# A change to a kernel

A Trainium2 kernel in raw Bass. Each change is traced through the code before it is run; then its result is given, and at the end why.

## The inputs

From the reference program:

~~~python
D_MODEL = 1024
BATCH = 1
SEQ = 512
DEPTH = 2
N_GROUPS = 4
MIX_WIDTH = D_MODEL
GROUP_WIDTH = MIX_WIDTH // N_GROUPS
HEAD_DIM = 64
GROUP_HEADS = GROUP_WIDTH // HEAD_DIM
Q_BLOCK = 128
MLA_Q_LORA = 192
MLA_KV_LORA = 128
MLA_NOPE_DIM = 64
MLA_ROPE_DIM = 32
MLA_V_DIM = HEAD_DIM
ROPE_THETA = 10000.0
IDX_HEADS = 4
IDX_DIM = 32
DSA_TOPK = 256
NSA_KV_DIM = HEAD_DIM
CMP_LEN = 32
CMP_STRIDE = 16
SEL_LEN = 64
SEL_TOPN = 16
WINDOW = 512
EPS = 1e-6
NEG_INF = -1e30
kernel_name = "hymba_mla_fox_dsa_nsa_adaln"
PROJ_WIDTH = sum(w for _, w in SEGMENTS)
_drawn_inputs = setup_inputs
def setup_inputs(seed: int = 0) -> dict:
    key = jax.random.key(seed)
    ks = jax.random.split(key, 20)
    f32 = jnp.float32
    nrm = lambda k, shape, s: jax.random.normal(k, shape, f32) * s
    D = D_MODEL
    return {
        "x": nrm(ks[0], (BATCH, SEQ, D), 1.0),
        "c": nrm(ks[1], (BATCH, D), 1.0),
        "rms_g": 1.0 + nrm(ks[2], (DEPTH, D), 0.05),
        "w_ada": nrm(ks[3], (DEPTH, D, 3 * D), 0.5 * D ** -0.5),
        "b_ada": nrm(ks[4], (DEPTH, 3 * D), 0.01),
        "w_in": nrm(ks[5], (DEPTH, D, PROJ_WIDTH), D ** -0.5),
        "mla_q_norm": 1.0 + nrm(ks[6], (DEPTH, MLA_Q_LORA), 0.05),
        "mla_w_uq": nrm(ks[7], (DEPTH, MLA_Q_LORA, GROUP_HEADS * (MLA_NOPE_DIM + MLA_ROPE_DIM)), MLA_Q_LORA ** -0.5),
        "mla_kv_norm": 1.0 + nrm(ks[8], (DEPTH, MLA_KV_LORA), 0.05),
        "mla_w_ukv": nrm(ks[9], (DEPTH, MLA_KV_LORA, GROUP_HEADS * (MLA_NOPE_DIM + MLA_V_DIM)), MLA_KV_LORA ** -0.5),
        "fox_b_f": 3.0 + nrm(ks[10], (DEPTH, GROUP_HEADS), 0.5),
        "nsa_cmp_pos": nrm(ks[11], (DEPTH, 2, CMP_LEN, NSA_KV_DIM), 0.1),
        "nsa_cmp_w1": nrm(ks[12], (DEPTH, 2, CMP_LEN * NSA_KV_DIM, NSA_KV_DIM), (CMP_LEN * NSA_KV_DIM) ** -0.5),
        "nsa_cmp_w2": nrm(ks[13], (DEPTH, 2, NSA_KV_DIM, NSA_KV_DIM), NSA_KV_DIM ** -0.5),
        "out_norm_g": 1.0 + nrm(ks[14], (DEPTH, MIX_WIDTH), 0.05),
        "w_out": nrm(ks[15], (DEPTH, MIX_WIDTH, D), MIX_WIDTH ** -0.5),
        "final_g": 1.0 + nrm(ks[16], (D,), 0.05),
    }
def setup_inputs(seed=0):
    import zlib
    import numpy as np
    out = dict(_drawn_inputs(seed))
    spreads = {}
    factors = {'b_ada': 2.789,
     'mla_q_norm': 8.0,
     'mla_kv_norm': 5.253,
     'fox_b_f': 11.797,
     'nsa_cmp_pos': 4.664,
     'out_norm_g': 3.214}
    for name, (base, spread) in spreads.items():
        noise = np.random.default_rng([zlib.crc32(name.encode()), seed]).standard_normal(out[name].shape)
        drawn = base * np.exp(spread * noise) if base else spread * noise
        out[name] = __import__('jax').numpy.asarray(drawn.astype(out[name].dtype))
    for name, factor in factors.items():
        out[name] = (out[name] * factor).astype(out[name].dtype)
    return out
~~~

## The kernel

This version passes the check below. Parts that the changes do not touch are left out, as marked.

~~~python
from contextlib import ExitStack
import numpy as np
import concourse.bass as bass
from concourse import mybir
F32 = mybir.dt.float32
BF16 = mybir.dt.bfloat16
ALU = mybir.AluOpType
ACT = mybir.ActivationFunctionType
AX_X = mybir.AxisListType.X
P = 128
D, SEQ, DEPTH = 1024, 512, 2
KD = D // P
NB = SEQ // P
H, HD = 4, 64
GW = H * HD
Q_LORA, KV_LORA, ROPE = 192, 128, 32
QK_W = HD + ROPE
TOPK = min(256, SEQ // 4)
CMP_LEN, CMP_STRIDE = 32, 16
N_CMP = (SEQ - CMP_LEN) // CMP_STRIDE + 1
NCP = 32
CMP_J = CMP_LEN // 2
LO_ROW = 32
EPS = 1e-6
MASKED = -1e30
TAKEN = -3e38
LOWEST = -2e38
F32R = mybir.dt.float32r
SPLIT = {"A1": (276, "t"), "A2": (128, "c"), "IQ": (128, "c"), "CM": (128, "c"), "FQ": (256, "c"), "FK": (256, "c"),
# ... lines 30 to 37 left out
N_GATE, N_SS = 4, 8
ADA_CHUNKS = 4
# ... lines 40 to 50 left out
STEP_NO = {s: n for n, s in enumerate(STEPS)}
MIXERS = ["mla", "fox", "sel", "win", "dsa"]
UNITS = [(m, i, h) for m in MIXERS for i in range(NB) for h in range(H)]
NUN = len(UNITS)
OUT_COL = {"mla": 0, "fox": GW, "dsa": 2 * GW, "sel": 3 * GW, "win": 3 * GW}
# ... lines 56 to 62 stand in the diff
    def split(c):
        return [("split", c, p) for p in range(PIECES)]
    def proj(name, part=None):
        st = steps_of(name)
# ... lines 67 to 72 left out
    ada_chunks = (N_GATE + N_SS) * ADA_CHUNKS
# ... lines 74 to 76 left out
    for t in range(NUN):
# ... lines 78 to 90 left out
        c = SPLIT_NAMES.index(name) + 1
# ... lines 92 to 97 left out
        last = FILLERS[t // PER_FILL - 1]
        if t >= PER_FILL and last[:2] == "GZ" and n in (1, 2, 4):
            items.append({1: ("sig", int(last[2]), 0), 2: ("sig", int(last[2]), 1), 4: ("silu", int(last[2]))}[n])
        for at, what in ((2, ("kc",)), (4, ("fsplit",)), (6, ("fb", 0)), (8, ("fb", 1)), (10, ("fb", 2)), (12, ("fb", 3)), (CS_AT, ("cs", 0)), (CS_AT + 1, ("cs", 1)), (CS_AT + 2, ("csoft",)), (CS_AT + 5, ("cden",)), (CS_AT + 7, ("cturn",)),
                         (CS_AT + 9, ("cval", 0)), (CS_AT + 11, ("cval", 1)), (22, ("gn", 0)), (70, ("gn", 1)),
                         (78, ("gn", 3))) + tuple((at + i, ("gss", m, i)) for at, m in ((18, 0), (57, 1), (69, 3))
# ... lines 104 to 111 stand in the diff
                    items.append(("adasum", j // ADA_CHUNKS - 1))
            done_chunks = upto
    assert done_chunks == ada_chunks
    items += [("unit", NUN), ("sig", 2, 0), ("sig", 2, 1), ("adasum", N_GATE + N_SS - 1)] + [("yT", k) for k in CT_ORDER[:2]]
    items += [("unit", NUN + 1)] + [("yT", k) for k in CT_ORDER[2:4]] + [("unit", NUN + 2), ("silu", 2)] + [("gss", 2, i) for i in range(NB)]
# ... lines 117 to 140 left out
POS = {u: n for n, u in enumerate(RING_UNITS)}
# ... lines 142 to 144 left out
        return KD * SPLIT[SPLIT_NAMES[n % NSP]][0]
    return {"uq": UQ_W, "ukv": UKV_W, "cmpk": CMPW_W, "cmpv": CMPW_W, "ada": SLOT}[kind]
WIDTHS = [unit_width(u) for u in RING_UNITS]
OFFSETS = [sum(WIDTHS[:n]) for n in range(NR + 1)]
# ... lines 149 to 154 stand in the diff
        out[name] = (at, at + w)
        at += w
    return out, at
PR, PR_W = columns([("b_gate", KD), ("b_next", 2 * KD), ("rms_next", KD), ("out_g", KD), ("q_g", 2), ("kv_g", 1),
                    ("b_f", H), ("pos", 2 * CMP_J), ("w2k", 2 * HD), ("w2v", HD)])
P0, P0_W = columns([("b_first", 2 * KD), ("rms_first", KD), ("fin_g", KD), ("c", KD), ("mean", P), ("one", 1),
                    ("eps", 1), ("late", 1)])
CO, CO_W = columns([("ident", P), ("alibi", H * SEQ), ("mask", SEQ), ("cmpb", NB * H * NCP), ("cos", NB * 16),
                    ("sin", NB * 16), ("selrow", H * P)])
def program(nc, x_t, first, w_first, w_all, par, const, y_t):
    xs = nc.dram_tensor("xs", (P, KD, SEQ), F32).ap()
    with ExitStack() as ctx:
        def sb(name, shape, dt=F32):
            return ctx.enter_context(nc.sbuf_tensor(name, shape, dt))
        def sem(name):
            return ctx.enter_context(nc.semaphore(name))
        h_hi, h_lo = sb("h_hi", [P, KD, SEQ], F32R), sb("h_lo", [P, KD, SEQ], F32R)
        ring = [sb(f"ring{n}", [P, w]) for n, w in enumerate((KD * A1_W, SLOT, KD * A1_W))]
        w_hi, w_lo = ([sb(f"{n}{j}", [P, w], F32R) for j, w in enumerate((KD * A1_W, SLOT))] for n in ("w_hi", "w_lo"))
# ... lines 174 to 176 left out
        fq, fk = sb("fq", [P, 2, SEQ]), sb("fk", [P, 2, SEQ])
        mq, mk = sb("mq", [P, H, SEQ]), sb("mk", [P, H, SEQ])
# ... lines 179 to 181 left out
        fb = sb("fb", [P, H, SEQ])
        cst, prm, prf = sb("cst", [P, CO_W]), sb("prm", [P, PR_W]), sb("prf", [P, P0_W])
        sc, sct = sb("sc", [P, KD]), sb("sct", [P, KD])
        mod, gs = sb("mod", [P, 3 * KD]), sb("gs", [P, KD])
        acc = sb("acc", [P, 2, 256])
        rb = sb("rb", [P, SEQ])
# ... lines 188 to 205 left out
        ps = ctx.enter_context(nc.psum_tensor("ps", [P, 8, 512], F32))
# ... lines 207 to 209 left out
        xT = flat_s.rearrange("p (k t) -> p k t", k=KD)
# ... lines 211 to 234 left out
        sqr = [pr_[0], pr_[1]]
        sqa = pr_[2]
# ... lines 237 to 242 left out
        def fst(name):
            return prf[:, P0[name][0]:P0[name][1]]
# ... lines 245 to 248 left out
        late, eps, one = fst("late"), fst("eps"), fst("one")
        w_loaded = [sem(f"w_loaded{n}") for n in range(RING)]
        s_hi = sem("s_hi")
        s_lo = sem("s_lo")
        w_done = sem("w_done")
        w_direct = sem("w_direct")
        w_ada = sem("w_ada")
        par_loaded, first_loaded, const_loaded = sem("par_loaded"), sem("first_loaded"), sem("const_loaded")
        x_moved = sem("x_moved")
# ... lines 258 to 264 stand in the diff
            return layer_sems[-1]
        arrived = lsem("arrived")
        s_xg, s_hhi, s_h = lsem("s_xg"), lsem("s_hhi"), lsem("s_h")
        s_proj, s_evac = lsem("s_proj"), lsem("s_evac")
        s_ikd, s_ikp, s_ikh, s_ikT = lsem("s_ikd"), lsem("s_ikp"), lsem("s_ikh"), lsem("s_ikT")
        s_idx, s_relu, s_isc = lsem("s_idx"), lsem("s_relu"), lsem("s_isc")
        s_top, s_selm = lsem("s_top"), lsem("s_selm")
        s_lss, s_llr, s_lat, s_latp, s_latT = (lsem(n) for n in ("s_lss", "s_llr", "s_lat", "s_latp", "s_latT"))
        s_uq, s_uqe, s_ukv, s_ukve = lsem("s_uq"), lsem("s_uqe"), lsem("s_ukv"), lsem("s_ukve")
        s_rope = lsem("s_rope")
        s_mqp, s_mq, s_mkp, s_mk = lsem("s_mqp"), lsem("s_mq"), lsem("s_mkp"), lsem("s_mk")
        s_fa, s_fl, s_fls, s_flp, s_fcum = (lsem(n) for n in ("s_fa", "s_fl", "s_fls", "s_flp", "s_fcum"))
        s_fbp, s_fb = lsem("s_fbp"), lsem("s_fb")
        s_gd, s_ge, s_gsig = lsem("s_gd"), lsem("s_ge"), lsem("s_gsig")
        s_blk, s_hide, s_hid, s_kcp, s_kc = (lsem(n) for n in ("s_blk", "s_hide", "s_hid", "s_kcp", "s_kc"))
        s_cs, s_csub, s_cexp, s_pc = lsem("s_cs"), lsem("s_csub"), lsem("s_cexp"), lsem("s_pc")
        s_csum = lsem("s_csum")
        s_pctp, s_pct, s_cpv, s_co = lsem("s_pctp"), lsem("s_pct"), lsem("s_cpv"), lsem("s_co")
        s_sc, s_ttr, s_exp, s_tr = lsem("s_sc"), lsem("s_ttr"), lsem("s_exp"), lsem("s_tr")
        s_pta, s_ptd, s_pv, s_norm = lsem("s_pta"), lsem("s_ptd"), lsem("s_pv"), lsem("s_norm")
        s_sig, s_silu, s_grs, s_y = lsem("s_sig"), lsem("s_silu"), lsem("s_grs"), lsem("s_y")
        s_acc, s_adap, s_mod = lsem("s_acc"), lsem("s_adap"), lsem("s_mod")
        s_yp, s_oThi, s_oT = lsem("s_yp"), lsem("s_oThi"), lsem("s_oT")
        s_out, s_x, s_sq, s_sqa, s_ms, s_rb = (lsem(n) for n in ("s_out", "s_x", "s_sq", "s_sqa", "s_ms", "s_rb"))
        s_cast, s_swap, s_kvs, s_kvr, s_fpart = (lsem(n) for n in ("s_cast", "s_swap", "s_kvs", "s_kvr", "s_fpart"))
        d_link, a_link = lsem("d_link"), lsem("a_link")
        nums = [s.num for s in layer_sems]
        assert nums == list(range(nums[0], nums[0] + len(nums)))
        def linker(eng, s):
            count = [0]
            def link(ins):
                count[0] += 1
                ins.then_inc(s, 1)
                eng.wait_ge(s, count[0])
            return link
# ... lines 300 to 315 left out
        BANK, before, user = {}, {}, {}
        for n, s in enumerate(STEPS):
            if s[2] == "v":
                BANK[s], before[s] = MISC, None
                continue
# ... lines 321 to 323 left out
        N_PREP = sum(1 for s in STEPS if s not in filler_steps)
        def wait_step(eng, layer, s):
            if s == last_of[s[0]]:
                wait_done(eng, layer, SPLIT_NAMES.index(s[0]))
            else:
                eng.wait_ge(s_proj, sum(1 for q in STEPS[:STEP_NO[s] + 1] if q != last_of[q[0]]))
# ... lines 330 to 332 left out
        def _(sp):
            sp.dma_start(prf[:], first).then_inc(first_loaded, 16)
            sp.dma_start(ring[0][:, 0:KD * A1_W], w_first[:, N_SS * SLOT:FIRST_W]).then_inc(w_loaded[0], 16)
            for n in range(N_SS):
                if n + 1 == RING:
                    sp.dma_start(xT, x_t).then_inc(x_moved, 16)
                    sp.wait_ge(s_lo, PIECES)
                elif n + 1 > RING:
                    sp.wait_ge(setup_pe, n + 1 - RING)
                sp.dma_start(ring[(n + 1) % RING][:, 0:SLOT], w_first[:, n * SLOT:n * SLOT + SLOT])\
                    .then_inc(w_loaded[(n + 1) % RING], 16)
            sp.dma_start(prm[:], par[0]).then_inc(par_loaded, 16)
            sp.dma_start(cst[:], const).then_inc(const_loaded, 16)
            def used(layer, pos):
                if pos < 0:
                    if layer == 0:
                        sp.wait_ge(setup_pe, N_SS + pos + 1)
# ... lines 350 to 352 left out
                if kind == "split":
                    sp.wait_ge(s_lo, PIECES * (layer * NSP + n + 1))
                elif kind == "ada":
                    sp.wait_ge(w_ada, N_SS + layer * (N_GATE + N_SS) + n + 1)
                else:
                    sp.wait_ge(w_direct, layer * 4 + ["uq", "ukv", "cmpk", "cmpv"].index(kind) + 1)
            def load(layer, pos):
# ... lines 360 to 362 left out
                if layer == DEPTH - 1 and kind == "ada" and number >= N_GATE:
                    sp.sem_inc(w_loaded[n], 16)
                    return
                sp.dma_start(ring[n][:, 0:WIDTHS[pos]], w_all[layer, :, OFFSETS[pos]:OFFSETS[pos] + WIDTHS[pos]])\
                    .then_inc(w_loaded[n], 16)
            for layer in range(DEPTH):
                for pos in range(RING if layer else 0, NR - 2):
                    load(layer, pos)
                if layer:
                    sp.wait_ge(x_moved, layer * 16 * (KD + 1) + 16)
                sp.wait_ge(s_y, 4)
                sp.dma_start(xT, x_t if layer == 0 else xs).then_inc(x_moved, 16)
                for pos in range(NR - 2, NR):
                    load(layer, pos)
                if layer + 1 < DEPTH:
                    for pos in range(RING):
                        load(layer + 1, pos)
                    for k in range(KD):
                        sp.wait_ge(s_x, k + 1)
                        sp.dma_start(xs[:, k, :], xT[:, k, :]).then_inc(x_moved, 16)
                sp.sem_inc(arrived, 1)
                sp.wait_ge(go, layer + 1)
# ... lines 385 to 391 stand in the diff
        def _(pe):
            mm, tp = nc.tensor.matmul, nc.tensor.transpose
            free = {}
            def take(banks, *by):
                for b in dict.fromkeys(free[b] for b in banks if b in free):
                    pe.wait_ge(*b)
                for b, f in zip(banks, by * len(banks) if len(by) == 1 else by):
                    free[b] = f
            def three(out, lhs, rhs, k, start, stop):
                mm(out, lhs[0][k], rhs[0][k], start=start, stop=False)
                mm(out, lhs[0][k], rhs[1][k], start=False, stop=False)
                return mm(out, lhs[1][k], rhs[0][k], start=False, stop=stop)
            def operands(s):
                name, i, how = s
                ws = split_done(SPLIT_NAMES.index(name))
# ... lines 407 to 412 left out
            def bank_out(s):
                n = SPLIT[s[0]][0] if s[2] == "t" else SEQ
# ... lines 415 to 417 left out
            def proj(layer, s, k0, k1):
                name = s[0]
                if k0 == 0:
                    if s == steps_of(name)[0]:
                        pe.wait_ge(s_lo, layer * (PIECES * NSP) + PIECES * (SPLIT_NAMES.index(name) + 1))
# ... lines 423 to 472 left out
            def kvs(layer):
# ... lines 474 to 477 left out
                last.then_inc(s_kvs, 1)
# ... lines 479 to 530 left out
            def fbT(layer, h):
                if h == 0:
                    pe.wait_ge(s_fpart, 2)
# ... lines 534 to 562 left out
            def scores(u):
                m, i, h = UNITS[u]
                w = P * (i + 1)
                if (i, h) == (0, 0):
# ... lines 567 to 569 left out
                    elif m == "fox":
                        pe.wait_ge(s_cast, 1)
                        pe.wait_ge(s_evac, STEP_NO[last_of["FK"]] + 1)
                    elif m == "sel":
                        pe.wait_ge(s_swap, 1)
# ... lines 575 to 628 left out
            def adasum(layer, n):
# ... lines 630 to 634 left out
                for m in range(2):
                    last = mm(ps[:, MISC, m:m + 1], acc[:, n % 2, P * m:P * m + P], one, start=True, stop=True)
                last.then_inc(s_adap, 1)
            def yT(layer, k):
                j = CT_ORDER.index(k)
                pe.wait_ge(s_y, 3 if j < 6 else 4)
                if j < 2:
                    pe.wait_ge(s_ttr, NUN - 1 + j)
# ... lines 643 to 647 left out
            def out(layer, n, k0, k1):
# ... lines 649 to 656 left out
                if k0 == 0 and n >= 4:
                    pe.wait_ge(s_x, n - 3)
# ... lines 659 to 661 left out
                    pe.wait_ge(s_oT, j + 1)
                    lhs = [[w[:, k, P * (n % 2):P * (n % 2) + P]] for w in ws]
                    rhs = [[h[:, k, :]] for h in (h_hi, h_lo)]
                    last = three(ps[:, n % 4, :], lhs, rhs, 0, j == 0, j == KD - 1)
                if k1 == KD:
                    last.then_inc(w_done if n % 2 else s_out, 1)
            def rms(layer):
                pe.wait_ge(s_sqa, KD - 2)
                mm(ps[:, 7, :], fst("mean"), sqa[:, :], start=True, stop=False)
                pe.wait_ge(s_sq, KD)
                mm(ps[:, 7, :], fst("mean"), sqr[(KD - 1) % 2][:, :], start=False, stop=True).then_inc(s_ms, 1)
            do = {"first": first_unit, "proj": proj, "ik": ik, "idx": idx, "foxT": foxT, "lat": lat, "kvs": kvs, "uq": uq,
                  "ukv": ukv, "hid": hid, "kc": kc, "mq": mqT, "mk": mkT, "fb": fbT, "cs": cs, "cturn": cmp_turn,
                  "cval": cmp_values, "unit": unit, "adasum": adasum, "yT": yT, "out": out, "rms": rms}
            pe.wait_ge(first_loaded, 16)
            for n in range(N_SS):
                if n == N_SS - 2:
                    pe.wait_ge(setup_sq, KD - 1)
                    mm(ps[:, 0, :], fst("mean"), xg[:, 0, :], start=True, stop=True).then_inc(setup_ms, 1)
# ... lines 681 to 683 left out
                for m in range(2):
                    for k in range(DVE_TILES, KD):
                        mm(first_sums(n)[:, m, :], w[:, k, P * m:P * m + P], sc[:, k:k + 1], start=k == DVE_TILES,
                           stop=False)
                pe.wait_ge(w_ada, n + 1)
                for m in range(2):
                    last = mm(first_sums(n)[:, m, :], acc[:, n % 2, P * m:P * m + P], one, start=False, stop=True)
                last.then_inc(setup_pe, 1)
            pe.wait_ge(setup_dve, SETUP_DVE)
            pe.wait_ge(setup_fill, 3)
# ... lines 694 to 700 left out
        def _(act):
            a, cp = nc.scalar.activation, nc.scalar.copy
            lo, hi = slice(0, 64), slice(64, P)
# ... lines 704 to 710 left out
            def norm(layer):
                for k in range(KD):
                    act.wait_ge(s_xg, k + 1)
                    a(h_hi[:, k, :], xg[:, k, :], ACT.Identity, bias=mod[:, k:k + 1]).then_inc(s_hhi, 1)
            def evac(layer, s, k0, k1):
# ... lines 716 to 734 left out
                elif name == "SW" and i == 0:
# ... lines 736 to 738 left out
                    cp(sw_k[1][hi, :], sw_k[0][lo, :]).then_inc(s_swap, 1)
# ... lines 740 to 760 left out
            def latr(layer):
                act.wait_ge(s_fa, 1)
                link(a(fe[:, :, :], fa[:, :, :], ACT.Exp, scale=-1.0))
                a(fl[:, :, :], fe[:, :, :], ACT.Ln, bias=1.0).then_inc(s_fl, 1)
                act.wait_ge(s_gd, 1)
                a(ge[:, :, :, :], gd[:, :, :, :], ACT.Exp).then_inc(s_ge, 1)
                act.wait_ge(s_lss, 1)
                link(a(llr[:, 0, :], lss[:, 0, :], ACT.Ln, bias=eps, scale=1.0 / Q_LORA))
                a(lss[:, 0, :], llr[:, 0, :], ACT.Exp, scale=-0.5).then_inc(s_llr, 1)
            def kvs(layer):
                act.wait_ge(s_kvs, 1)
                a(llr[:, 1, :], ps[:, 6, 0:NB], ACT.Ln, bias=eps, scale=1.0 / KV_LORA).then_inc(s_kvr, 1)
                act.wait_ge(s_kvr, 1)
# ... lines 774 to 777 left out
            def idx(layer, i):
                w = P * (i + 1)
                for h in range(H):
# ... lines 781 to 783 left out
                    a(rl[:, h, 0:w], ps[:, 4 + h, 0:w], ACT.Relu, scale=H ** -0.5).then_inc(s_relu, 1)
            def lat(layer):
                act.wait_ge(s_latp, 1)
                g = par_("q_g")
                a(qlT[0], ps[:, 4, :], ACT.Copy, scale=g[:, 0:1]).then_inc(s_latT, 1)
                a(qlT[1][0:64, :], ps[0:64, 5, :], ACT.Copy, scale=g[0:64, 1:2]).then_inc(s_latT, 1)
# ... lines 790 to 796 left out
            def ukv(layer):
                for i in range(NB):
# ... lines 799 to 805 left out
                    a(v_tm[:, i].rearrange("p (h e) -> p h e", h=H), kv[:, :, HD:2 * HD], ACT.Copy,
                      scale=r).then_inc(s_ukve, 1)
            def hid(layer):
                act.wait_ge(w_direct, layer * 4 + 4)
                hp = ps[0:HD, 4, 0:2 * NCP].rearrange("p (s n) -> p s n", s=2)[:, :, 0:N_CMP]
                a(hide[:, :, 0:N_CMP], hp, ACT.Exp, scale=-1.0).then_inc(s_hide, 1)
# ... lines 812 to 822 left out
            def fsplit(layer):
                cp(sel_r[:, :], con("selrow"))
                act.wait_ge(s_fcum, 1)
                cp(f_parts[0:H, :], fcum).then_inc(s_fpart, 1)
# ... lines 827 to 830 left out
            def csoft(layer):
                act.wait_ge(s_csub, 1)
                a(pc[:, :, :, 0:N_CMP], pc[:, :, :, 0:N_CMP], ACT.Exp).then_inc(s_cexp, 1)
# ... lines 834 to 836 left out
            def unit(layer, t):
                if t < NUN:
# ... lines 839 to 841 left out
                    a(buf, buf, ACT.Exp, bias=nmx[:, t:t + 1], scale=-1.0, accum_out=rsum[:, t:t + 1]).then_inc(s_exp, 1)
                u = t - 2
                if 0 <= u < NUN and u % 2 == 0:
# ... lines 845 to 849 left out
            def sigmoid(layer, g, half):
                if half == 0:
                    act.wait_ge(s_evac, STEP_NO[last_of[f"GZ{g}"]] + 1)
                    link(a(ez_of[g], ez_of[g], ACT.Ln, bias=1.0))
                else:
                    a(ez_of[g], ez_of[g], ACT.Exp, scale=-1.0).then_inc(s_sig, 1)
            gn_order = {0: 1, 1: 2, 3: 3, 2: 4}
            def group_norm(layer, m, i):
                act.wait_ge(s_norm, {0: 4, 1: 8, 3: 16, 2: 20}[m])
                link(a(squares, o_sb[:, i, GW * m:GW * m + GW].rearrange("p (a b) -> p a b", a=2), ACT.Square,
                       accum_out=gss[:, m, i:i + 1]))
                if i == NB - 1:
                    link(a(gln[:, m, :], gss[:, m, :], ACT.Ln, bias=eps, scale=1.0 / GW))
                    a(grs[:, m, :], gln[:, m, :], ACT.Exp, scale=-0.5).then_inc(s_grs, 1)
            def yT(layer, k):
                act.wait_ge(s_yp, CT_ORDER.index(k) + 1)
                j = CT_ORDER.index(k)
                a(h_hi[:, k, :], ps[:, 2 + j % 2, :], ACT.Copy, scale=par_("out_g")[:, k:k + 1]).then_inc(s_oThi, 1)
            def x(layer, k):
                act.wait_ge(s_x, k + 1)
                if k >= 3:
                    act.wait_ge(s_sqa, k - 2)
                dst = sqa if k == 0 else sqr[k % 2]
                a(dst[:, :], xT[:, k, :], ACT.Square).then_inc(s_sq, 1)
            def rms(layer):
                act.wait_ge(s_ms, 1)
                link(a(rb[:, :], ps[:, 7, :], ACT.Ln, bias=eps))
                link(a(rb[:, :], rb[:, :], ACT.Exp, scale=-0.5))
            do = {"split": split, "norm": norm, "first": first_unit, "proj": evac, "latr": latr, "ik": ik, "idx": idx,
                  "lat": lat, "kvs": kvs, "uq": uq, "ukv": ukv, "hid": hid, "kc": kc,
                  "mq": lambda layer: heads(mq, s_mqp, s_mq), "mk": lambda layer: heads(mk, s_mkp, s_mk),
                  "fsplit": fsplit, "fb": fbT, "csoft": csoft, "cturn": cmp_turn, "unit": unit, "sig": sigmoid, "gss": group_norm, "yT": yT, "x": x, "rms": rms}
            nc.scalar.preload_act_table_set("natural_log_exp_and_others")
            act.wait_ge(first_loaded, 16)
            a(sct[:, :], fst("c"), ACT.Exp, scale=-1.0).then_inc(setup_act, 1)
# ... lines 885 to 888 left out
            for k in range(KD):
                a(xg[:, k, :], xT[:, k, :], ACT.Square).then_inc(setup_act, 1)
            act.wait_ge(setup_ms, 1)
            a(rb[:, :], ps[:, 0, :], ACT.Ln, bias=eps).then_inc(setup_act, 1)
            act.wait_ge(setup_act, KD + 2)
            a(rb[:, :], rb[:, :], ACT.Exp, scale=-0.5).then_inc(setup_act, 1)
            act.wait_ge(setup_dve, SETUP_DVE)
            act.wait_ge(setup_fill, 3)
            with act.Fori(0, DEPTH) as layer:
                link = linker(act, a_link)
                for kind, *args in MAIN:
                    if kind in do:
                        do[kind](layer, *args)
                act.sem_inc(arrived, 1)
                act.wait_ge(go, layer + 1)
        @block.vector
        def _(dve):
            v = nc.vector
            def heads_of(ap):
                return ap.rearrange("p (h e) -> p h e", h=H)
            def norm(layer):
                for k in range(KD + 1):
                    if k < KD:
                        v.scalar_tensor_tensor(out=xg[:, k, :], in0=xT[:, k, :], scalar=gs[:, k:k + 1], in1=rb[:, :],
                                               op0=ALU.mult, op1=ALU.mult).then_inc(s_xg, 1)
                    if k:
                        dve.wait_ge(s_hhi, k)
                        v.scalar_tensor_tensor(out=h_lo[:, k - 1, :], in0=xg[:, k - 1, :], scalar=mod[:, k - 1:k],
                                               in1=h_hi[:, k - 1, :].bitcast(F32), op0=ALU.add,
                                               op1=ALU.subtract).then_inc(s_h, 1)
            def casts(layer):
                dve.wait_ge(const_loaded, 16)
                v.tensor_copy(identb[:, :], ident)
                v.tensor_copy(maskb[:, :], con("mask")[:, SEQ - P:SEQ]).then_inc(s_cast, 1)
            def latr(layer):
# ... lines 924 to 926 left out
                link(v.tensor_tensor(fy[:, :, :], tm[:, :, C_FF:C_FF + H], bf, ALU.add))
                v.scalar_tensor_tensor(out=fa[:, :, :], in0=fy[:, :, :], scalar=-1.0, in1=fy[:, :, :],
                                       op0=ALU.mult, op1=ALU.max).then_inc(s_fa, 1)
                v.tensor_scalar(gd[:, :, :, :].rearrange("p i h b -> p i (h b)"), tm[:, :, C_NG:C_NG + 3 * H],
                                -1.0, 80.0, ALU.mult, ALU.min).then_inc(s_gd, 1)
                for i in range(NB):
                    link(v.tensor_tensor_reduce(squares_l[:, 0:Q_LORA], tm[:, i, 0:Q_LORA], tm[:, i, 0:Q_LORA], 1.0, 0.0,
                                                ALU.mult, ALU.add, lss[:, 0, i:i + 1]))
# ... lines 935 to 941 left out
                v.tensor_tensor(qn, tm[:, :, 0:Q_LORA], lss[:, 0, :].unsqueeze(2).broadcast_to([P, NB, Q_LORA]),
                                ALU.mult).then_inc(s_lat, 1)
# ... lines 944 to 954 left out
            def blocks(layer):
                dve.wait_ge(s_evac, STEP_NO[last_of["CM"]] + 1)
                pos = par_("pos").rearrange("p (s j) -> p s j", s=2)
                for s in range(2):
                    src = bass.AP(tensor=cmp2[:, s, :].tensor, offset=cmp2[:, s, :].offset,
                                  ap=[cmp2[:, s, :].ap[0], [2, CMP_J], [CMP_STRIDE, N_CMP]])
                    v.tensor_tensor(blk[:, s], src, pos[:, s, :].unsqueeze(2).broadcast_to([P, CMP_J, N_CMP]),
                                    ALU.add).then_inc(s_blk, 1)
            def rope(x1, x2, y1, y2):
# ... lines 964 to 969 left out
                v.tensor_tensor(y2, rt[2], rt[3], ALU.add).then_inc(s_rope, 1)
# ... lines 971 to 980 left out
            def foxT(layer):
                dve.wait_ge(s_flp, 1)
                v.tensor_tensor_scan(fcum, one[0:H, :].broadcast_to([H, SEQ]), ps[0:H, 7, :], 0.0, ALU.mult,
                                     ALU.add).then_inc(s_fcum, 1)
            def fsplit(layer):
                dve.wait_ge(s_fpart, 1)
                v.tensor_tensor(f_parts[LO_ROW:LO_ROW + H, :], fcum, f_parts[0:H, :].bitcast(F32),
                                ALU.subtract).then_inc(s_fpart, 1)
            def idx(layer, i):
                w = P * (i + 1)
                for h in range(H):
                    dve.wait_ge(s_relu, H * (i - 1) + h + 1)
                    before_ = con("mask")[:, SEQ - w:SEQ] if h == 0 else work[i][:, :]
                    v.scalar_tensor_tensor(out=work[i][:, :], in0=rl[:, h, 0:w],
                                           scalar=tm[:, i, C_IW + h:C_IW + h + 1], in1=before_,
                                           op0=ALU.mult, op1=ALU.add).then_inc(s_isc, 1)
                    dve.wait_ge(s_isc, H * (i - 1) + h + 1)
            def hid(layer):
# ... lines 999 to 1002 left out
                v.tensor_tensor(hidk[:, 0:N_CMP], hp[:, 0, :], hidr[:, 0, 0:N_CMP], ALU.mult).then_inc(s_hid, 1)
                v.tensor_tensor(hidv[:, :, 0:N_CMP], hp[:, 1:2, :].broadcast_to([HD, H, N_CMP]),
                                hidr[:, 1:2, 0:N_CMP].broadcast_to([HD, H, N_CMP]), ALU.mult).then_inc(s_hid, 1)
# ... lines 1006 to 1014 left out
            def select(layer):
                dve.wait_ge(s_top, 2 * len(tops))
                for i in range(1, NB):
                    v.tensor_scalar(selm[i][:, :], work[i][:, :], LOWEST, MASKED, ALU.is_gt, ALU.mult).then_inc(s_selm, 1)
            def csoft(layer):
# ... lines 1020 to 1031 left out
                v.tensor_scalar(pcv, pcv, HD ** -0.5, None, ALU.mult).then_inc(s_csub, 1)
            def cmp_sums(layer):
# ... lines 1034 to 1037 left out
                v.tensor_tensor(cfac[:, :, :], crec[:, :, :], gsig[:, :, :, 0], ALU.mult).then_inc(s_pc, 1)
# ... lines 1039 to 1046 left out
            def normalise(g):
# ... lines 1048 to 1058 left out
                if m in ("sel", "win"):
                    link(v.tensor_tensor(otmp, o, fac, ALU.mult))
                    v.tensor_tensor(heads_of(dst), heads_of(dst), otmp, ALU.add).then_inc(s_norm, 1)
                else:
                    v.tensor_tensor(heads_of(dst), o, fac, ALU.mult).then_inc(s_norm, 1)
            def unit(layer, t):
                if t < NUN:
                    m, i, h = UNITS[t]
                    w = P * (i + 1)
                    bias = {"mla": con("mask")[:, SEQ - w:SEQ], "fox": fb[:, h, 0:w]}.get(m, alibi[:, h, SEQ - w:SEQ])
# ... lines 1069 to 1073 left out
                    scale = QK_W ** -0.5 if m == "mla" else HD ** -0.5
                    v.tensor_tensor_reduce(pr_[t % 3][:, 0:w], ps[:, 2 + t % 2, 0:w], bias, -scale, 3e38,
                                           ALU.add, ALU.min, nmx[:, t:t + 1]).then_inc(s_ttr, 1)
# ... lines 1077 to 1086 left out
            def silu(layer, g):
# ... lines 1088 to 1090 left out
                v.tensor_tensor(z, z, ez_of[g], ALU.mult).then_inc(s_silu, 1)
            grs_order = [0, 1, 3, 2]
            def gn(layer, m):
                dve.wait_ge(s_grs, grs_order.index(m) + 1)
                dve.wait_ge(s_silu, silus.index(m) + 1)
# ... lines 1096 to 1100 left out
            def ada_tiles(w, n, tiles, wait):
                dst = acc[:, n % 2, :]
                for k in tiles:
                    if k == 0:
                        last = v.tensor_scalar(dst, w[:, k, :], sc[:, k:k + 1], None, ALU.mult)
                    else:
                        last = v.scalar_tensor_tensor(out=dst, in0=w[:, k, :], scalar=sc[:, k:k + 1], in1=dst,
                                                      op0=ALU.mult, op1=ALU.add)
                    wait(last, k)
            def ada(layer, n, c):
# ... lines 1111 to 1115 left out
                def wait(last, k):
# ... lines 1117 to 1120 left out
                    else:
                        link(last)
                ada_tiles(raw(u).rearrange("p (k c) -> p k c", k=KD), n, (2 * c, 2 * c + 1), wait)
            def adasum(layer, n):
# ... lines 1125 to 1127 left out
                v.tensor_tensor(mod[:, c:c + 2], ps[:, MISC, 0:2], b, ALU.add).then_inc(s_mod, 1)
                if n == N_GATE + N_SS - 1:
                    dve.wait_ge(s_mod, n + 1)
                    link(v.scalar_tensor_tensor(out=gs[:, :], in0=mod[:, KD:2 * KD], scalar=1.0, in1=par_("rms_next"),
                                                op0=ALU.add, op1=ALU.mult))
            def yT(layer, k):
                j = CT_ORDER.index(k)
                dve.wait_ge(s_oThi, j + 1)
                v.scalar_tensor_tensor(out=h_lo[:, k, :], in0=ps[:, 2 + j % 2, :], scalar=par_("out_g")[:, k:k + 1],
                                       in1=h_hi[:, k, :].bitcast(F32), op0=ALU.mult, op1=ALU.subtract).then_inc(s_oT, 1)
            def x(layer, k):
                if k % 2 == 0:
                    dve.wait_ge(s_out, k // 2 + 1)
                else:
                    wait_done(dve, layer, NSP - 4 + k // 2)
                if k == 0:
                    dve.wait_ge(x_moved, layer * (16 * (KD + 1)) + 32)
                v.scalar_tensor_tensor(out=xT[:, k, :], in0=ps[:, k % 4, :], scalar=mod[:, 2 * KD + k:2 * KD + k + 1],
                                       in1=xT[:, k, :], op0=ALU.mult, op1=ALU.add).then_inc(s_x, 1)
            do = {"norm": norm, "first": casts, "proj": evac, "latr": latr, "blk": blocks, "ik": ik, "uq": uq, "ukv": ukv, "foxT": foxT, "fsplit": fsplit, "idx": idx,
                  "hid": hid, "top": top, "selm": select, "csoft": csoft, "cden": cmp_sums, "cval": cmp_out,
                  "unit": unit, "silu": silu, "gn": gn, "ada": ada, "adasum": adasum, "yT": yT, "x": x}
            dve.wait_ge(first_loaded, 16)
            def first_mod(n):
                dve.wait_ge(setup_pe, n + 1)
                v.tensor_tensor(mod[:, 2 * n:2 * n + 2].unsqueeze(2), first_sums(n),
                                fst("b_first")[:, 2 * n:2 * n + 2].unsqueeze(2), ALU.add).then_inc(setup_dve, 1)
            for t in (hidv, pc, vcd):
                v.memset(t[...], 0.0).then_inc(setup_fill, 1)
            dve.wait_ge(setup_act, 1)
            v.tensor_scalar(sct[:, :], sct[:, :], 1.0, None, ALU.add).then_inc(setup_sum, 1)
            dve.wait_ge(setup_sum, 1)
            v.reciprocal(sct[:, :], sct[:, :]).then_inc(setup_sum, 1)
            dve.wait_ge(setup_sum, 2)
            v.tensor_tensor(sc[:, :], sct[:, :], fst("c"), ALU.mult).then_inc(setup_dve, 1)
            dve.wait_ge(setup_dve, 1)
            count = [2]
            for n in range(N_SS):
# ... lines 1166 to 1168 left out
                def wait(last, k):
                    if k == DVE_TILES - 1:
                        last.then_inc(w_ada, 1)
                    else:
                        count[0] += 1
                        last.then_inc(setup_sum, 1)
                        dve.wait_ge(setup_sum, count[0])
# ... lines 1176 to 1180 left out
            v.scalar_tensor_tensor(out=gs[:, :], in0=mod[:, KD:2 * KD], scalar=1.0, in1=fst("rms_first"),
                                   op0=ALU.add, op1=ALU.mult).then_inc(setup_dve, 1)
            dve.wait_ge(setup_dve, SETUP_DVE)
            dve.wait_ge(setup_fill, 3)
            dve.wait_ge(setup_act, KD + 3)
            with dve.Fori(0, DEPTH) as layer:
                link = linker(dve, d_link)
                for kind, *args in MAIN:
                    if kind in do:
                        do[kind](layer, *args)
                dve.wait_ge(s_x, KD)
# ... lines 1192 to 1197 stand in the diff
        def _(pool):
            g = nc.gpsimd
            def split(layer, c, p, src=None):
# ... lines 1201 to 1204 left out
            def x(layer, k):
                if 1 <= k < KD - 1:
                    pool.wait_ge(s_sq, k + 1)
# ... lines 1208 to 1213 stand in the diff
                pool.wait_ge(setup_act, k + 2)
                if k > 1:
                    pool.wait_ge(setup_sq, k - 1)
                g.tensor_tensor(xg[:, 0, :], xg[:, 0, :], xg[:, k, :], ALU.add).then_inc(setup_sq, 1)
            with pool.Fori(0, DEPTH) as layer:
                for kind, *args in MAIN:
                    if kind == "split":
                        split(layer, *args)
                    elif kind == "x":
                        x(layer, *args)
# ... lines 1224 to 1229 stand in the diff
    def put(name, a):
        a = np.asarray(a, f)
        out[:a.shape[0], CO[name][0]:CO[name][1]] = a.reshape(a.shape[0], -1)
    p = np.arange(P)
    slopes = (2.0 ** (-8.0 * (np.arange(H) + 1) / H)).astype(f)
    c = np.arange(SEQ) - (SEQ - P)
# ... lines 1236 to 1239 left out
    t = np.arange(SEQ).reshape(NB, P).T
# ... lines 1241 to 1332 left out
~~~

## The check

Each version is built for the chip and then run in the instruction-level simulator with its race detector on. The run must end, and the outputs must be finite and agree with the reference within bounds. A version can fail by a data race, a semaphore race, a deadlock, NaN or inf, wrong values, a read of memory that it has not written, or a refusal by the build. The simulator fills memory that was never written with NaN and refuses most reads of bytes that still belong to an earlier tile. The race detector takes semaphore waits and drains, with what follows from them, as order. Queue order serves between TensorE's matmuls and transposes, except in the row-tile case below; on another engine it does not order a compute instruction's write after an earlier compute instruction's read, whatever the distance. It also counts as data races, when nothing orders them, two engines on one PSUM bank and 32-partition quadrant, reads included; two matmuls from different row tiles of one tiling mode into one bank and quadrant; and two Pool instructions in which different Q7 cores both read or both write the same 16 partitions, the cores being counted from each operand's start partition. A wait on an engine's compute instruction covers its earlier compute instructions. Most reads of SBUF or PSUM bytes last written under another tensor's name are refused, padding included.

## Change 1, to the kernel above

~~~diff
--- before.py
+++ after.py
@@ -56,7 +56,7 @@
 FILLERS = SPLIT_NAMES[6:16]
 PER_FILL = NUN // len(FILLERS)
 CS_AT = 26
-ADA_FROM = 48
+ADA_FROM, ADA_TO = 48, 78
 CT_ORDER = [0, 1, 2, 3, 6, 7, 4, 5]
 def main_items():
     items = []
@@ -104,8 +104,8 @@
                                                      for i in range(NB)):
             if t == at:
                 items.append(what)
-        if t >= ADA_FROM:
-            upto = ada_chunks * (t - ADA_FROM + 1) // (NUN - ADA_FROM)
+        if ADA_FROM <= t < ADA_TO:
+            upto = ada_chunks * (t - ADA_FROM + 1) // (ADA_TO - ADA_FROM)
             for j in range(done_chunks, upto):
                 items.append(("ada", j // ADA_CHUNKS, j % ADA_CHUNKS))
                 if j % ADA_CHUNKS == 2 and j > ADA_CHUNKS:
@@ -149,6 +149,7 @@
 A1_W = SPLIT["A1"][0]
 FIRST_W = N_SS * SLOT + KD * A1_W
 C_QL, C_IK, C_IW, C_FF, C_NG, C_KR = 0, 192, 224, 228, 232, 244
+FIN_POOL = (3, 6)
 def columns(widths):
     at, out = 0, {}
     for name, w in widths:
@@ -258,7 +259,7 @@
         go = sem("go")
         setup_act, setup_dve, setup_pe, setup_sq, setup_ms = (
             sem(n) for n in ("setup_act", "setup_dve", "setup_pe", "setup_sq", "setup_ms"))
-        setup_fill, setup_sum, fin_out, y_stored = sem("setup_fill"), sem("setup_sum"), sem("fin_out"), sem("y_stored")
+        setup_fill, setup_sum, fin_out, fin_pool, y_stored = sem("setup_fill"), sem("setup_sum"), sem("fin_out"), sem("fin_pool"), sem("y_stored")
         layer_sems = []
         def lsem(name):
             layer_sems.append(sem(name))
@@ -385,7 +386,10 @@
                 if layer + 1 < DEPTH:
                     sp.dma_start(prm[:], par[layer + 1]).then_inc(par_loaded, 16)
             for k in range(KD):
-                sp.wait_ge(fin_out, k + 1)
+                if k in FIN_POOL:
+                    sp.wait_ge(fin_pool, FIN_POOL.index(k) + 1)
+                else:
+                    sp.wait_ge(fin_out, k + 1 - sum(j < k for j in FIN_POOL))
                 sp.dma_start(y_t[:, k, :], xT[:, k, :]).then_inc(y_stored, 16)
             sp.wait_ge(y_stored, 16 * KD)
         @block.tensor
@@ -1192,6 +1196,8 @@
                 dve.sem_inc(arrived, 1)
                 dve.wait_ge(go, layer + 1)
             for k in range(KD):
+                if k in FIN_POOL:
+                    continue
                 v.scalar_tensor_tensor(out=xT[:, k, :], in0=xT[:, k, :], scalar=fst("fin_g")[:, k:k + 1], in1=rb[:, :],
                                        op0=ALU.mult, op1=ALU.mult).then_inc(fin_out, 1)
         @block.gpsimd
@@ -1208,6 +1214,7 @@
                     if k > 1:
                         pool.wait_ge(s_sqa, k - 1)
                     g.tensor_tensor(sqa[:, :], sqa[:, :], sqr[k % 2][:, :], ALU.add).then_inc(s_sqa, 1)
+            pool.wait_ge(first_loaded, 16)
             for p in range(PIECES):
                 split(0, 0, p, ring[0][:, :])
             for k in range(1, KD):
@@ -1224,6 +1231,9 @@
                 pool.wait_ge(arrived, 4)
                 pool.sem_clear(range(nums[0], nums[0] + len(nums)))
                 pool.sem_inc(go, 1)
+            for k in FIN_POOL:
+                g.scalar_tensor_tensor(out=xT[:, k, :], in0=xT[:, k, :], scalar=fst("fin_g")[:, k:k + 1], in1=rb[:, :],
+                                       op0=ALU.mult, op1=ALU.mult).then_inc(fin_pool, 1)
 def _constants():
     f = np.float32
     out = np.zeros((P, CO_W), f)
~~~

### Trace

1. Hunks in order.
 - `ADA_FROM, ADA_TO = 48, 78`: new constant.
 - `main_items`: the 48 ada chunks run over t = 48..77 instead of 48..79. This touches MAIN order, `acc`, `w_ada`, `s_adap`, `s_mod` and bank MISC.
 - `FIN_POOL = (3, 6)`.
 - New semaphore `fin_pool`.
 - SP's final stores wait on `fin_pool` or on a reduced `fin_out` count.
 - DVE skips k = 3 and 6 in the final scaling.
 - Pool gains `wait_ge(first_loaded, 16)` at its start.
 - Pool gains two `scalar_tensor_tensor` on xT, `fin_g` and rb after its loop.

2. Chunk counts. `ada_chunks = (4 + 8) * 4 = 48` and NUN = 5·4·4 = 80. Let m = t − 47, so `upto = 48*m//30`.
 - t=48 gives 1, t=49 gives 3, t=50 gives 4, t=51 gives 6, t=52 gives 8, t=53 gives 9.
 - Middle, t=62: m=15, upto 24.
 - Last, t=77: m=30, upto 48.
 - `done_chunks = upto` stands under the `if`, as its indentation shows. At t = 78 and 79 nothing is issued, and `assert done_chunks == ada_chunks` holds with 48.

3. Are the adasum items still complete and in order? `j % 4 == 2 and j > 4` fires for j = 6, 10, ..., 46 and gives adasum 0..10. The tail appends `("adasum", N_GATE + N_SS - 1)` = 11 after `("unit", NUN)`. Twelve in all, each after the four chunks of its own unit. adasum 0 follows chunk 6 while its chunks are 0..3; adasum 11 follows chunk 47.

4. Can `acc` be overwritten too early? Unit n writes `acc[:, n % 2]` at chunk 4n, and the matmul of adasum n−2 reads the same half. That adasum item follows chunk 4(n−1)+2, two chunks before 4n. For n=2: adasum 0 after chunk 6 at t=51, chunk 8 at t=53 (m=6 issues chunk 8). The relative order is that of the parent, so waits by unit number mean the same. The DVE waits at the start of `ada` are in omitted lines; no printed line in them is altered.

5. Does moving chunks change a consumer of `mod` or `gs`? Gates write `mod[16:24]`, read by `x` after the units. The rest write `mod[0:16]`: `norm`, at the layer's head, reads `mod[0:8]`, and `gs` is made from `mod[8:16]`. `gs` is written at adasum 11, still in the tail, so nothing moves ahead of a reader.

6. MISC bank. The adasum matmuls into `ps[:, MISC, m:m+1]` now fall up to about two units earlier. PE's `take` fetches a bank's last user from `free`, filled in trace order, so a wait made through it follows the new order. The lines of `adasum` that would show whether it calls `take` are omitted. The fixed items near here (57, 69, 70, 78) are `gss` and `gn`, which name no MISC matmul.

7. Could the ring deadlock? SP loads position q after q−3 has been used. Ada units now begin every 2.5 units of t instead of 2.67. The ring order is `RING_UNITS`, made in omitted lines. If it follows MAIN, a cycle would need three later ring units to start while one is still open. The last two positions load only after `sp.wait_ge(s_y, 4)`; since ada items only move earlier relative to splits, an ada unit does not drift into those two by this change. The placement of split pieces is unprinted, so a small doubt remains. Units of width 276 must avoid ring slot 1; A1 is the only such split shown (8·276 words).

8. The last layer's skipped ada units: `sp.sem_inc(w_loaded[n], 16)` keeps every count, whatever the position, so the DVE's w_loaded waits are still met.

9. SP store counts at the end. DVE increments `fin_out` for k = 0, 1, 2, 4, 5, 7, as 1..6. SP's waits: k=0→1, 1→2, 2→3, 4→5−1=4, 5→6−1=5, 7→8−2=6. For k=3 it waits `fin_pool` 1 and for k=6 `fin_pool` 2, and Pool's order is 3 then 6. Each DMA waits for exactly its own slice's writer. `y_stored` still reaches 128.

10. Is the Pool read of xT and rb ordered? Pool passes `pool.wait_ge(arrived, 4)` in the second iteration before its final instructions.
 - DVE: `dve.wait_ge(s_x, KD)` precedes `dve.sem_inc(arrived, 1)`, so all eight xT writes have completed.
 - ACT: rb's last write is `link(a(rb..., Exp...))`, and the link waits `a_link` before `act.sem_inc(arrived, 1)`. That wait also covers the earlier Squares that read xT[:, 3] and xT[:, 6], so the Pool's in-place write is after those reads.
 - The DMA into xT was awaited by DVE through `x_moved` at `x` with k=0.
 - The store to `xs` happens only when `layer + 1 < DEPTH`; layer 1's reload of xT waits on `x_moved` for it.

 All four arrivals are required, so no three can let Pool through.

11. Is Pool against DVE a race at the end? DVE writes slices 0,1,2,4,5,7, Pool writes 3 and 6; rb and fin_g are only read. SBUF port sharing between them delays, and does not corrupt. On Pool itself all operands start at partition 0, so each core stays on its own 16 partitions. The two instructions use disjoint slices and need no wait between them.

12. `fin_g` bytes: `prf` is loaded once by SP's first DMA with `first_loaded` to 16. Pool now waits `first_loaded` 16 at its head, and that semaphore is outside `layer_sems`, so it is never cleared. SP issues that DMA with no wait before it, so the added wait cannot block.

13. `fin_pool` is allocated before `layer_sems`, so `assert nums == list(range(...))` stays contiguous, and `pool.sem_clear` does not reach it. The count of named semaphores is near a hundred, under the 256 on the core, of which some are reserved.

14. Is `scalar_tensor_tensor` legal on Pool? Operands are all SBUF fp32, 512 elements, with a [P, 1] pointer scalar; no PSUM is touched, which is Pool's stated prohibition. The Trainium skill does not say whether Pool implements this opcode; Pool already runs the two-input `tensor_tensor`. This is the second doubt. The arithmetic is the same pair of fp32 multiplies, so the values should agree.

15. Weighing. No certain fault appears. The riskiest new access is the Pool's read of rb and in-place write of xT, closed by `pool.wait_ge(arrived, 4)` behind ACT's link and DVE's `s_x` wait. Remaining doubts are the opcode on Pool and the unprinted ring order. The forecast is a pass.

Verdict before the run: it passes the check (chance of passing: 80 in 100).

### Result

The version was refused by the build.

~~~text
ValueError: I-5553: Engine Pool is invalid for TensorScalarPtr instruction. Must be DVE. A scalar_tensor_tensor runs only on the Vector engine (DVE), and the compiler refuses the program. Use nc.vector.scalar_tensor_tensor
  line 1339, in kernel: program(nc, *aps, y_t)
  line 1203, in program: @block.gpsimd
  line 1235, in _: g.scalar_tensor_tensor(out=xT[:, k, :], in0=xT[:, k, :], scalar=fst("fin_g")[:, k:k + 1], in1=rb[:, :],
~~~

## Trying a fix

Step 14 raised this opcode as a doubt. The build rejects it: `g.scalar_tensor_tensor` (line 1235) becomes TensorScalarPtr, which only DVE runs. Pool must keep slices 3 and 6, so two `g.tensor_tensor` multiplies, the form Pool already runs, replace it, with a wait between and doubled `fin_pool` counts.

~~~diff
--- before.py
+++ after.py
@@ -388,5 +388,5 @@
             for k in range(KD):
                 if k in FIN_POOL:
-                    sp.wait_ge(fin_pool, FIN_POOL.index(k) + 1)
+                    sp.wait_ge(fin_pool, 2 * FIN_POOL.index(k) + 2)
                 else:
                     sp.wait_ge(fin_out, k + 1 - sum(j < k for j in FIN_POOL))
@@ -1232,7 +1232,9 @@
                 pool.sem_clear(range(nums[0], nums[0] + len(nums)))
                 pool.sem_inc(go, 1)
-            for k in FIN_POOL:
-                g.scalar_tensor_tensor(out=xT[:, k, :], in0=xT[:, k, :], scalar=fst("fin_g")[:, k:k + 1], in1=rb[:, :],
-                                       op0=ALU.mult, op1=ALU.mult).then_inc(fin_pool, 1)
+            for n, k in enumerate(FIN_POOL):
+                g.tensor_tensor(xT[:, k, :], xT[:, k, :], fst("fin_g")[:, k:k + 1].broadcast_to([P, SEQ]),
+                                ALU.mult).then_inc(fin_pool, 1)
+                pool.wait_ge(fin_pool, 2 * n + 1)
+                g.tensor_tensor(xT[:, k, :], xT[:, k, :], rb[:, :], ALU.mult).then_inc(fin_pool, 1)
 def _constants():
     f = np.float32
~~~

Pool now issues only `tensor_tensor`, and the wait for 1 or 3 orders the in-place second multiply after the first. The stores of slices 3 and 6 wait for 2 and 4, each the count of its last write. The product order is unchanged. New risks are the broadcast `fin_g` operand on Pool and a fault in the moved ada chunks that the refused build hid; both look small. Chance of passing: 84 in 100.

The patched version passed the check.

The run confirms that the build takes two `g.tensor_tensor` multiplies, with the broadcast `fin_g` operand, and that the check passes. The patched version was not run on a chip. It cures the fault, and slices 3 and 6 stay on Pool for one more instruction each. "Pool now issues only `tensor_tensor`" is a guess about `split`, whose body is left out; it holds for Pool's printed compute calls.

## Why change 1 failed

The deciding rule comes from the message: a `scalar_tensor_tensor` runs only on the Vector engine. One such call on another engine is enough for the refusal; shapes, dtypes, waits and the order of events play no part.

Before the change, the printed `scalar_tensor_tensor` calls, the final scaling among them, stood under `@block.vector`, and Pool's printed compute calls were `g.tensor_tensor`. That placement kept these lines legal.

On a chip. The build refuses this version, so no program exists and nothing reaches a chip.

The trace in hindsight. Step 14 met the deciding place and left it as a doubt: "Pool already runs the two-input `tensor_tensor`." That one opcode is legal says nothing of another. The printed code showed the contrast: before the change, every printed `scalar_tensor_tensor` belonged to `v`, and `g` was printed only with `tensor_tensor`. That is a warning and not a proof. With no line to close it, it should have stayed the leading risk in step 15, and 80 was too high. Step 15 wrongly calls Pool's access to `rb` and xT the riskiest and forecasts a pass.

Step 4 also has a wrong number. Chunk 6 needs `upto` of at least 7; step 2 gives 6 at t = 51 and 8 at t = 52, so chunk 6 and adasum 0 fall at t = 52. Chunk 8 at t = 53 is right, and the order argued there stands.

The order and counting in steps 9, 10 and 13 recount correctly. Step 7's doubt about the ring did not come true: the patched version keeps the moved ada chunks and passes.

To carry over. When a change moves an operation from one engine to another, check that the new engine accepts that very instruction, a `scalar_tensor_tensor` on Pool in this case. A `tensor_tensor` already running on Pool does not show it.
